# A change to a kernel

A Trainium2 kernel in raw Bass. Each change is traced through the code before it is run; then its result is given, and at the end why.

## The inputs

From the reference program:

~~~python
D_MODEL = 1024
BATCH = 1
SEQ = 256
DEPTH = 2
ATTN_HEADS = 8
ATTN_HEAD_DIM = 64
ATTN_WIDTH = ATTN_HEADS * ATTN_HEAD_DIM
IDX_HEADS = 4
IDX_HEAD_DIM = 64
MAX_TOPK = 256
Q_BLOCK = 128
HGRN_HEADS = 4
HGRN_KEY_DIM = 128
HGRN_VAL_DIM = 128
HGRN_F_WIDTH = HGRN_HEADS * HGRN_KEY_DIM
HGRN_WIDTH = HGRN_HEADS * HGRN_VAL_DIM
HGRN_CHUNK = 64
D_FF = -(-8 * D_MODEL // (3 * 256)) * 256
ROPE_THETA = 10000.0
EPS = 1e-6
IN_WIDTHS = (ATTN_WIDTH, ATTN_WIDTH, ATTN_WIDTH,
             IDX_HEADS * IDX_HEAD_DIM, IDX_HEAD_DIM, IDX_HEADS,
             HGRN_F_WIDTH, HGRN_F_WIDTH, HGRN_WIDTH, HGRN_WIDTH,
             D_MODEL, D_MODEL)
D_IN = sum(IN_WIDTHS)
DEPTH_2 = 1
D_MIX = D_MODEL
ATTN_WIDTH_2 = D_MIX // 2
HEAD_DIM = 64
N_HEADS = ATTN_WIDTH_2 // HEAD_DIM
CONV_WIDTH = D_MIX - ATTN_WIDTH_2
CONV_GROUPS = CONV_WIDTH // HEAD_DIM
CONV_K = 31
D_IN_2 = 3 * ATTN_WIDTH_2 + N_HEADS + 2 * CONV_WIDTH
D_FF_2 = int(math.ceil((8 * D_MODEL / 3) / 256) * 256)
def setup_inputs(seed=0):
    out = dict(first_inputs(seed))
    for name, value in second_inputs(seed + 1).items():
        if name != "x":
            out[name + "_2"] = value
    return out
def setup_inputs(seed=0):
    import zlib
    import numpy as np
    out = dict(_drawn_inputs(seed))
    spreads = {}
    factors = {'norm_mix': 4.07,
     'norm_ffn': 4.4,
     'q_norm': 8.0,
     'k_norm': 8.0,
     'hgrn_norm': 8.0,
     'hgrn_lower_bound': 6.234,
     'conv_b_2': 64.0,
     'conv_ln_g_2': 37.312,
     'conv_ln_b_2': 200.0,
     'mix_pre_g_2': 13.019,
     'mix_post_g_2': 34.224,
     'ffn_pre_g_2': 27.312,
     'ffn_post_g_2': 36.6,
     'ada_b_2': 4.0}
    for name, (base, spread) in spreads.items():
        noise = np.random.default_rng([zlib.crc32(name.encode()), seed]).standard_normal(out[name].shape)
        drawn = base * np.exp(spread * noise) if base else spread * noise
        out[name] = __import__('jax').numpy.asarray(drawn.astype(out[name].dtype))
    for name, factor in factors.items():
        out[name] = (out[name] * factor).astype(out[name].dtype)
    return out
~~~

## The kernel

This version passes the check below. Parts that the changes do not touch are left out, as marked.

~~~python
import math
from contextlib import ExitStack
import numpy as np
import concourse.bass as bass
from concourse import mybir
F32 = mybir.dt.float32
F32R = mybir.dt.float32r
I32 = mybir.dt.int32
U8 = mybir.dt.uint8
ALU = mybir.AluOpType
ACT = mybir.ActivationFunctionType
AX = mybir.AxisListType.X
P = 128
# ... lines 14 to 23 left out
FF = 2816
FS = FF // 256
# ... lines 26 to 34 left out
UC = 256
COLS = {}
for _name, _n in (("norm_mix", 16), ("norm_ffn", 16), ("hgrn_norm", 2), ("lb", 8), ("mix_pre", 8), ("mix_post", 8),
                  ("ffn_pre", 8), ("ffn_post", 8), ("ada_b", 48), ("conv_b", 4), ("ln_g", 4), ("ln_b", 4),
# ... lines 39 to 41 left out
CCOLS = {"ident": (0, 128), "vis": (128, 256), "inv": (384, 32), "eps": (416, 1)}
# ... lines 43 to 48 left out
def ffn_units(b):
    out = []
    for i in range(FS):
        out += [("gate", b, i, UC * i, UC), ("up", b, i, FF + UC * i, UC)]
        if i:
            out.append(("down", b, i - 1, 0, 0))
    out.append(("down", b, FS - 1, 0, 0))
    return out
def plan_units():
    units = []
    for b in range(2):
        units += [("tw", b, "ix" + str(j), W_IQ, UC + IKW) for j in range(2)]
        for name, w, kind, n in (("aq", W_AQ, "tw", 2), ("ak", W_AK, "tw", 2), ("av", W_AV, "tw", 2),
                                 ("hf", W_HF, "fm", 2), ("hq", W_HQ, "fm", 2), ("hg", W_HG, "fm", 2),
                                 ("ga", W_GA, "fm", 2), ("hi", W_HI, "tw", 2)):
            units += [(kind, b, name + str(j)) + ((w, 2 * UC) if kind == "tw" else (w + UC * j, UC)) for j in range(n)]
        units += [("fm", b, "ga" + str(j), W_GA + UC * j, UC) for j in (2, 3)]
        units += [("fm", b, "gb" + str(j), W_GB + UC * j, UC) for j in range(4)]
        units += [("merge", b, j, UC * j, UC) for j in range(4)]
        units += [("out", b, j, UC * j, UC) for j in range(4)]
        units += ffn_units(b)
    for name, w, kind in (("gate0", V_GATE, "fm"), ("val0", V_VAL, "fm"), ("f", V_F, "fm"),
                          ("q0", V_Q, "fm"), ("q1", V_Q + UC, "fm"), ("k0", V_K, "fm"), ("k1", V_K + UC, "fm"),
                          ("v0", V_V, "tm"), ("v1", V_V + UC, "tm"),
                          ("gate1", V_GATE + UC, "fm"), ("val1", V_VAL + UC, "fm")):
        units.append((kind, 2, name, w, UC if name != "f" else P))
    units += [("out", 2, j, UC * j, UC) for j in range(4)]
    units += ffn_units(2)
    return units
UNITS = plan_units()
U0 = {b: min(n for n, u in enumerate(UNITS) if u[1] == b) for b in range(3)}
# ... lines 80 to 88 stand in the diff
for _m in range(len(UNITS)):
    LANDED.append((LANDED[_m - RAW] if _m >= RAW else 0) + 16 * dmas_of(_m))
def scaled_after(u):
    return u[1] < 2 and (u[2] in ("ix0", "ix1", "aq0", "aq1", "ak0", "ak1") or u[0] in ("gate", "up") and u[2] < 2)
def shifted(u):
    return u[1] == 2 and (u[2] in ("gate0", "val0") or u[0] in ("gate", "up") and u[2] == 0)
def first_half(u):
    return u[0] == "tw" and u[2][-1] == "0"
def evac_engine(u):
    kind, b, name = u[:3]
    if kind == "up":
        return "gu"
    if kind == "merge" or (kind == "out" and b < 2) or (kind == "gate" and scaled_after(u)) or name in ("val0", "val1", "f") or shifted(u):
# ... lines 102 to 109 stand in the diff
            count[e] += 1
        if u[0] == "tw" and e:
            banks = out[-1][0]
            for x in banks:
# ... lines 114 to 119 stand in the diff
                bank = (bank + 1) % 4
# ... lines 121 to 128 stand in the diff
        return nc.alloc_sbuf_tensor_at(name, shape, dt, offset=base + int(off_kb * 1024))[:]
    raw = [at(f"raw{i}", [P, 2048], F32, 8 * i) for i in range(RAW)]
    wh = [at(f"w_hi{i}", [P, 2048], F32R, 48 + 8 * i) for i in range(SPL)]
    wl = [at(f"w_lo{i}", [P, 2048], F32R, 72 + 8 * i) for i in range(SPL)]
    xT = at("xT", [P, KC, T], F32, 96)
    hh = at("h_hi", [P, KC, T], F32R, 104)
    hl = at("h_lo", [P, KC, T], F32R, 112)
# ... lines 136 to 181 left out
    ada_sum = at("ada_sum", [P, ADA_LAYER, UC], F32, 128)
# ... lines 183 to 186 left out
    gu = at("gu", [P, 512], F32, 187)
# ... lines 188 to 200 left out
    def small(name, shape, dt=F32):
# ... lines 202 to 208 left out
    ones = small("ones", [P, P])
# ... lines 210 to 213 left out
    lbs = small("lower_bound", [P, 2, RH])
    oml = small("one_minus_lb", [P, 2, RH])
    iwh = small("iw_half", [P, NT, IH])
    top8 = small("top8", [P, 8])
    qss = small("qk_sumsq", [P, 2, NT * H])
    mx = small("row_max", [P, NT, H])
    den = small("row_sum", [P, NT, H])
# ... lines 221 to 226 stand in the diff
    ident = con[:, 0:P]
    vis = con[:, CCOLS["vis"][0]:CCOLS["vis"][0] + 256]
    inv = con[:, CCOLS["inv"][0]:CCOLS["inv"][0] + 32]
    eps = con[:, CCOLS["eps"][0]:CCOLS["eps"][0] + 1]
    def pc(name, i=0, n=1):
        o = COLS[name][0] + i
        return par[:, o:o + n]
    S = [nc.alloc_psum_tensor(f"stream{i}", [P, 512], F32)[:] for i in range(4)]
    A = [nc.alloc_psum_tensor(f"steps{i}", [P, 512], F32)[:] for i in range(4)]
    sem = nc.alloc_semaphore
    class Event:
        def __init__(self, name, n=1):
            self.sem, self.n, self.seen = sem(name), n, 0
        def at(self, b, i=0):
            return self.sem, b * self.n + i + 1
        def upto(self, b):
            return self.sem, (b + 1) * self.n
    class Lane:
        def __init__(self, name):
            self.sem, self.count, self.last = sem(name), 0, None
        def step(self):
            self.count += 1
            self.last = (self.sem, self.count)
            return self.sem, 1
        def mark(self, event):
            event.seen += 1
            self.last = (event.sem, event.seen)
            return event.sem, 1
    landed = [sem(f"raw_landed{i}") for i in range(RAW)]
    ada_landed = [sem(f"ada_landed{i}") for i in range(2)]
    split_hi, split_lo, unit_done = sem("split_hi"), sem("split_lo"), sem("unit_done")
    def lo_at(m):
        return split_lo, m + 1
    ada_summed, ada_done = sem("ada_summed"), sem("ada_done")
    evac = {"act": sem("evac_by_act"), "dve": sem("evac_by_dve")}
    x_in = [sem(f"x_in{j}") for j in range(4)]
    gains_in, par_in, out_done = sem("gains_in"), sem("params_in"), sem("out_done")
    ones_set, cact_set = Event("ones_set"), Event("cact_set")
    rope_arg, rope_trig, lb_exp, lb_set, lb_max = (Event(n) for n in ("rope_arg", "rope_trig", "lb_exp", "lb_set", "lb_max"))
    n_sq, n_ms, n_rs, n_hn, n_hi, n_lo = (Event(n, k) for n, k in (
        ("norm_squares", 4), ("norm_sum", 1), ("norm_rstd", 1), ("norm_out", 4), ("norm_hi", 4), ("norm_lo", 4)))
    n_fold, p_fold = Event("norm_squares_folded", 4), Event("post_squares_folded", 4)
    p_sq, p_ms, p_rs = Event("post_squares", 4), Event("post_sum"), Event("post_rstd")
    x_hi, x_lo, n_rt, rt_set = Event("x_gained_hi", 4), Event("x_gained_lo", 4), Event("rstd_turned"), Event("rstd_of_token_set")
    sg_silu, d_part = Event("gate_silu_set", 2), Event("down_part", 3)
# ... lines 272 to 280 stand in the diff
    s_mm, s_relu, s_used, s_sel = (Event(n, k) for n, k in (
        ("score_products", 2), ("score_relu", 2), ("relu_used", 2), ("selected", 2)))
    qk_sq, qk_ss, qk_rs, qk_rot, qk_t, qkT_set = (Event(n, k) for n, k in (
        ("qk_squares", 2), ("qk_sums", 2), ("qk_rstd", 2), ("qk_rotated", 2), ("qk_transposed", 4), ("qkT_set", 4)))
    a_lg, a_mx, a_ex, a_pt, a_pte, a_pv, a_y, a_yt, a_hi, a_lo = (Event(n, k) for n, k in (
        ("logits", 8), ("row_max_set", 2), ("probs_set", 2), ("probs_transposed", 6), ("probsT_set", 6),
        ("attended", 2), ("y_scaled", 2), ("y_transposed", 2), ("ya_hi_set", 2), ("ya_lo_set", 2)))
    r_k, r_m, r_lv, r_o, r_sq, r_var, r_rs, r_y, r_hi, r_lo, r_free, r_copy = (
        Event(n, k) for n, k in (
# ... lines 290 to 292 left out
    r_diag = Event("diagonals_taken", 2)
    g_sig = Event("gates_set", 2)
    g_mix, g_hi, g_lo = Event("mixed", 4), Event("mixed_hi", 4), Event("mixed_lo", 4)
    f_gu, f_hi, f_lo = Event("gu_set", FS), Event("gu_hi_set", FS), Event("gu_lo_set", FS)
    evac["gu"] = f_gu.sem
    c_diag, c_tap, c_pe = Event("diagonals_set", 4), Event("last_chunk_summed"), Event("last_chunk_set")
    c_rows = Event("cum_rows_set")
    c_f, c_cum, c_conv, c_ms, c_mu, c_cen, c_sq, c_var, c_rs, c_aff, c_act, c_hi, c_lo = (
        Event(n, k) for n, k in (
# ... lines 302 to 306 left out
    def unit(b, name):
        return next(m for m, u in enumerate(UNITS) if u[1] == b and u[2] == name and u[0] in ("tm", "tw", "fm"))
    def ncols(m):
        return {"down": UC, "merge": UC}.get(UNITS[m][0], UNITS[m][4])
    def held(m):
        return 2048 if UNITS[m][0] in ("down", "merge") else (4 if UNITS[m][0] == "tw" else KC) * ncols(m)
    def bank(m, i=0):
        return S[BANKS[m][0][i]]
    def evacuated(m):
        return evac[evac_engine(UNITS[m])], BANKS[m][2]
    HEAD_ORDER = (0, 2, 1, 3, 4, 6, 5, 7)
    conv_bank = bank(UOUT[2] + 3)
# ... lines 319 to 331 left out
    def load_ada(sp, i):
        b, j = i // ADA_LAYER, i % ADA_LAYER
# ... lines 334 to 336 left out
        if i >= 2:
            sp.wait_ge(ada_summed, i - 1)
        sp.dma_start(ada_raw[i % 2].rearrange("p (k n) -> p k n", n=UC), block_cols(a["ada_w_2"], 0, UC * i, UC))\
            .then_inc(ada_landed[i % 2], 16)
    def load(sp, m):
# ... lines 342 to 345 left out
        if kind == "merge":
            half = slot.rearrange("p (k n) -> p k n", n=UC)
# ... lines 348 to 353 left out
        else:
            src = {"tm": "w_in", "tw": "w_in", "fm": "w_in", "out": "w_out", "gate": "w_ffn_in", "up": "w_ffn_in"}[kind]
# ... lines 356 to 380 left out
    def _(pe):
# ... lines 382 to 386 left out
        def stream(count, before=None, between=None):
            for _ in range(count):
                m = cur[0]
                cur[0] += 1
                kind, b, name, _, _ = UNITS[m]
                w = ncols(m)
                n_k = {"down": 2, "tw": 4}.get(kind, KC)
                hi = wh[m % SPL][:, 0:held(m)]
                lo = wl[m % SPL][:, 0:held(m)]
                hi = hi.rearrange("p (k n) -> p k n", k=n_k)
                lo = lo.rearrange("p (k n) -> p k n", k=n_k)
# ... lines 398 to 405 stand in the diff
                def ready(k):
                    for x in wait.pop(k, ()):
                        pe.wait_ge(*x)
                if kind == "tm":
                    for t in range(NT):
                        ts = slice(P * t, P * t + P)
                        for k in range(KC):
                            ready(k)
                            dst = bank(m)[:, UC * t:UC * t + w]
# ... lines 415 to 417 left out
                elif kind == "tw":
                    k0 = 0 if first_half(UNITS[m]) else 4
                    for t in range(NT):
                        ts = slice(P * t, P * t + P)
                        for k in range(4):
                            ready(k0 + k)
                            dst = bank(m, t)[:, 0:w]
# ... lines 425 to 427 left out
                elif kind == "merge":
                    for half, (x_h, x_l) in enumerate(((ya_h, ya_l), (yh_h, yh_l))):
                        ready(4 * half)
                        for n in range(2):
                            for k in range(4):
                                ws = (slice(None), 4 * half + k, slice(P * n, P * n + P))
                                mm = three(bank(m, half)[:, T * n:T * n + T], hi[ws], lo[ws], x_h[:, k, :],
                                           x_l[:, k, :], k == 0, k == 3)
                elif kind == "down":
# ... lines 437 to 439 left out
                    for n in range(KC):
                        for k in range(2):
                            ws = (slice(None), k, slice(P * n, P * n + P))
                            mm = three(A[n // 2][:, T * (n % 2):T * (n % 2) + T], hi[ws], lo[ws], g_h[:, k, :],
                                       g_l[:, k, :], name == 0 and k == 0 and n % 2 == 0,
                                       name == FS - 1 and k == 1)
                        if name == FS - 1 and n in (1, 3, 5):
                            mm.then_inc(d_part.sem, 1)
                else:
                    for n in range(w // P):
                        for k in range(KC):
                            ready(k)
                            ws = (slice(None), k, slice(P * n, P * n + P))
                            x_h, x_l, kk = h_h, h_l, k
                            if kind == "out" and b == 2:
                                x_h, x_l, kk = (ya_h, ya_l, k) if k < 4 else (yc_h, yc_l, k - 4)
                            dst = bank(m, n)[:, 0:T + 2] if shifted(UNITS[m]) else bank(m)[:, T * n:T * n + T]
                            mm = three(dst, hi[ws], lo[ws], x_h[:, kk, :], x_l[:, kk, :], k == 0, k == KC - 1)
# ... lines 458 to 471 stand in the diff
                mm = pe.matmul(A[0][:, 0:T], ones, hn[:, 2 * j, :], start=j == 0, stop=j == 3)
            mm.then_inc(n_ms.sem, 1)
        def square_sum(ni, j):
            pe.wait_ge(*n_sq.at(ni, j))
            for k in (2 * j, 2 * j + 1):
                mm = pe.matmul(A[0][:, 0:T], ones, hn[:, k, :], start=k == 0, stop=k == KC - 1)
            if j == 3:
                mm.then_inc(n_ms.sem, 1)
        def post_sum(i):
            if i:
                pe.wait_ge(*y_copied.at(0, 0))
            for j in range(4):
                pe.wait_ge(*p_fold.at(i, j))
                mm = pe.matmul(A[0][:, 0:T], ones, hn[:, 2 * j, :], start=j == 0, stop=j == 3)
            mm.then_inc(p_ms.sem, 1)
        def normed(ni, pairs=range(4)):
            return {2 * j: [n_lo.at(ni, j)] for j in pairs}
        def gained(ni, pairs=range(4)):
            return {2 * j: [x_lo.at(ni, j)] for j in pairs}
        def transposes(dst_banks, src, ev, chunks):
            for c in range(chunks):
                for t in range(NT):
                    mm = pe.transpose(dst_banks[c // 2][:, T * (c % 2) + P * t:T * (c % 2) + P * t + P],
                                      src[:, t, P * c:P * c + P], ident)
                if c % 2 == 1 or chunks == 1:
                    mm.then_inc(ev.sem, 1)
        def attend(b, qt, free):
# ... lines 499 to 503 left out
            for n, h in enumerate(HEAD_ORDER):
# ... lines 505 to 513 left out
                if n % 2:
                    mm.then_inc(a_lg.sem, 1)
# ... lines 516 to 518 left out
            for h in range(H):
                for s in range(qt + 1):
                    mm = pe.transpose(B[n_t // 4][:, P * (n_t % 4):P * (n_t % 4) + P], pr[:, h, P * s:P * s + P], ident)
                    n_t += 1
                    if n_t % 4 == 0:
                        mm.then_inc(a_pt.sem, 1)
# ... lines 525 to 532 left out
            mm.then_inc(a_pv.sem, 1)
# ... lines 534 to 536 left out
            for c in range(4):
                mm = pe.transpose(dst[:, P * c:P * c + P], ytm[:, qt, P * c:P * c + P], ident)
            mm.then_inc(a_yt.sem, 1)
            yield
        def last_chunk():
            for e, c in BANKS[UOUT[2] + 3][1]:
                pe.wait_ge(evac[e], c)
# ... lines 544 to 548 left out
            mm.then_inc(c_tap.sem, 1)
        def out_block(m, k, n, x_h, x_l, kk):
# ... lines 551 to 553 left out
            return three(bank(m)[:, T * n:T * n + T], hi[ws], lo[ws], x_h[:, kk, :], x_l[:, kk, :], k == 0 and n == 0,
                         k == KC - 1)
        def first_outs():
# ... lines 557 to 559 left out
            for i in range(SPL):
                pe.wait_ge(*lo_at(m + i))
                for e, c in BANKS[m + i][1]:
                    pe.wait_ge(evac[e], c)
# ... lines 564 to 573 left out
        def feed_forward(b):
            if b == 2:
                pe.wait_ge(*sh_lo.at(1))
                stream(1, gained(5), between=lambda j: square_sum(5, j))
                stream(1)
                stream(3 * FS - 2, normed(5))
                return
            stream(1, gained(2 * b + 1))
            norm_sum(2 * b + 1)
# ... lines 583 to 589 stand in the diff
            norm_sum(ni)
            stream(1, gained(ni, (2, 3)))
            pe.wait_ge(*n_rs.at(ni))
            for t in range(NT):
# ... lines 594 to 601 stand in the diff
            for t in range(NT):
                mm = pe.transpose(A[2][:, P * t:P * t + P], ikr[:, t, :], ident)
            mm.then_inc(i_t.sem, 1)
            stream(1)
            pe.wait_ge(*iT_set.upto(b))
            for qt in range(NT):
                n_s = P * (qt + 1)
# ... lines 609 to 613 left out
                mm.then_inc(s_mm.sem, 1)
# ... lines 615 to 618 left out
            stream(1, normed(ni, (0, 1)))
            stream(1, normed(ni, (2, 3)))
# ... lines 621 to 647 left out
            for g in range(2):
# ... lines 649 to 652 left out
                mm.then_inc(r_lv.sem, 1)
            for i in range(8):
                stream(LEVEL_UNITS[i])
                for g in range(2):
# ... lines 657 to 664 left out
                    mm.then_inc(r_lv.sem, 1)
# ... lines 666 to 668 left out
            for c in range(RH):
# ... lines 670 to 676 left out
                if c % 2:
                    mm.then_inc(r_o.sem, 1)
            for i in range(2):
                pe.wait_ge(*r_sq.at(b, i))
                pe.matmul(A[i][:, :], ones, scr[:, 2 * i:2 * i + 2, :].rearrange("p c t -> p (c t)"), start=True,
                          stop=True).then_inc(r_var.sem, 1)
            stream(1)
            stream(1, {0: [a_lo.upto(b)], 4: [r_lo.at(b)]})
            stream(3)
            stream(1, {2 * j: [g_lo.at(b, j)] for j in range(4)})
            stream(3)
            feed_forward(b)
        pe.wait_ge(*ones_set.at(0))
        mixer(0)
        mixer(1)
# ... lines 692 to 698 stand in the diff
        first = attend(2, 0, [evacuated(unit(2, "k1"))])
        second = attend(2, 1, [a_pte.at(2, 1)])
        next(first)
        stream(1)
        next(first)
        stream(1)
        next(second)
# ... lines 706 to 714 left out
        for k in range(4):
            pe.wait_ge(*(c_pe if k == 3 else c_conv).at(0))
            mm = pe.matmul(conv_bank[:, T:2 * T], ones, cv[:, k, :], start=k == 0, stop=k == 3)
        mm.then_inc(c_ms.sem, 1)
        next(second)
        pe.wait_ge(*c_sq.at(0))
        for k in range(4):
            mm = pe.matmul(conv_bank[:, 0:T], ones, scr[:, k, :], start=k == 0, stop=k == 3)
        mm.then_inc(c_var.sem, 1)
# ... lines 724 to 730 left out
    def _(act):
        lane = Lane("act_lane")
# ... lines 733 to 748 left out
        def step():
            cur[0] += 1
# ... lines 751 to 758 left out
        def emptied():
            lane.last = (evac["act"], BANKS[here()][2])
            return evac["act"], 1
        def unit_in(m=None):
            act.wait_ge(unit_done, (here() if m is None else m) + 1)
        def b2(m):
            return bank(m).rearrange("p (c t) -> p c t", c=2)
# ... lines 766 to 771 left out
        def shift_hi(i):
            f(xs_h[:, :, T:T + 2], mod[:, 3 * i, :].unsqueeze(2).broadcast_to([P, KC, 2]), ACT.Copy).then_inc(*lane.mark(sh_hi))
# ... lines 774 to 785 left out
        def normed_hi(ni):
            for j in range(4):
# ... lines 788 to 790 left out
                else:
                    for k in (2 * j, 2 * j + 1):
                        ins = f(hh[:, k, :], hn[:, k, :], ACT.Identity, bias=mod[:, 3 * (ni - 4), k:k + 1])
                        ins.then_inc(*(lane.mark(n_hi) if k % 2 else lane.step()))
        def post(i, src):
            for j in range(4):
# ... lines 797 to 802 left out
                if ev:
                    lane.last = (ev[0], BANKS[UOUT[2] + j][2])
# ... lines 805 to 832 left out
        def feed_forward(b):
            if b == 2:
                rstd(rs, A[0][:, 0:T], D, n_ms.at(5), n_rs)
            for i in range(FS):
# ... lines 837 to 847 left out
                else:
# ... lines 849 to 851 left out
                    f(sg[i % 2], bank(here()), ACT.Silu).then_inc(*emptied())
# ... lines 853 to 856 left out
                f(gu_h[i % 2].rearrange("p c t -> p (c t)"), gu, ACT.Copy).then_inc(f_hi.sem, 1)
# ... lines 858 to 861 left out
        def wide_evac(dst, c=0):
            for t in range(NT):
                how = dict(scale=rs_t[:, t:t + 1]) if scaled_after(UNITS[here()]) else {}
                ins = f(dst[:, t, :], bank(here(), t)[:, c:c + dst.shape[2]], ACT.Copy, **how)
                ins.then_inc(*(emptied() if t == NT - 1 else lane.step()))
        def mixer(b, x_ready):
            gain_of = lambda k: pc("norm_mix", 8 * b + k)
# ... lines 869 to 894 left out
            for t in range(NT):
                f(iq[:, t, :], bank(here(), t)[:, 0:UC], ACT.Copy, scale=rs_t[:, t:t + 1]).then_inc(*lane.step())
            wide_evac(ikw[:, :, 0:IKW], UC)
            split_ahead()
            if b == 0:
                f(cact, pc("c", 0, 8), ACT.Silu).then_inc(*lane.mark(cact_set))
            for j in range(2):
# ... lines 902 to 905 left out
                else:
                    for i, (dst, src) in enumerate(((iqT.rearrange("p c t -> p (c t)"), A[1]), (ikT, A[2][:, 0:T]))):
# ... lines 908 to 1020 left out
            for j in range(4):
                step()
                act.wait_ge(*evacuated(UOUT[b] + j))
                gained_hi(2 * b + 1, lambda k: pc("norm_ffn", 8 * b + k), j)
# ... lines 1025 to 1032 left out
        act.wait_ge(*gains_set.at(0))
        shift_hi(0)
        for j in range(4):
            act.wait_ge(*x_new.at(1, j))
            gained_hi(4, lambda k: gain[:, 0, k:k + 1], j)
# ... lines 1038 to 1046 left out
        def diagonals(n):
            for j in range(8 * n, min(8 * n + 8, CONV_K)):
                o = COLS["conv_w"][0] + CONV_K * 3 + j
                ins = f(diag[j], ident, ACT.Copy, scale=par[:, o:o + 1])
# ... lines 1051 to 1053 left out
        shifted_in(sgate, here(), ACT.Sigmoid, v_sig)
        tick(2)
        act.preload_act_table_set("natural_log_exp_and_others")
        unit_in()
        z = bank(here())[0:8, 0:T]
        bf = pc("b_f")[0:8, :]
        f(lfa, z, ACT.Abs, bias=bf).then_inc(*lane.step())
        act.wait_ge(*lane.last)
# ... lines 1062 to 1068 stand in the diff
                tick()
                unit_in()
                for n in range(2):
                    ins = f(dst[0:DH, 4 * j + n:4 * j + 4:2, :], b2(here())[DH * n:DH * n + DH], ACT.Copy)
                    ins.then_inc(*(emptied() if n else lane.step()))
                if i and j:
                    act.wait_ge(*n_lo.upto(4))
                diagonals(2 * i + j)
# ... lines 1077 to 1082 left out
        for j in range(2):
            tick()
            unit_in()
            f(v[:, :, UC * j:UC * j + UC], b2(here()), ACT.Copy).then_inc(*emptied())
# ... lines 1087 to 1094 left out
        f(cv[:, 3, :], conv_bank[:, 0:T], ACT.Identity, bias=pc("conv_b", 3)).then_inc(*lane.mark(c_pe))
# ... lines 1096 to 1103 left out
        for c in range(4):
            act.wait_ge(*c_aff.at(0, c))
            f(cv[:, c, :], cv[:, c, :], ACT.Silu, bias=pc("ln_b", c)).then_inc(*lane.mark(c_act))
            act.wait_ge(*lane.last)
            f(yc_h[:, c, :], cv[:, c, :], ACT.Copy).then_inc(*lane.mark(c_hi))
        post(0, lambda j: (b2(UOUT[2] + j), (unit_done, UOUT[2] + j + 1), (evac["act"], 1)))
        act.wait_ge(*gains_set.at(1))
        shift_hi(1)
        for j in range(4):
            act.wait_ge(*x2_new.at(0, j))
            gained_hi(5, lambda k: gain[:, 1, k:k + 1], j)
# ... lines 1115 to 1120 left out
    def _(dve):
        lane = Lane("dve_lane")
        cur = [0]
        tt, ts_, stt = dve.tensor_tensor, dve.tensor_scalar, dve.scalar_tensor_tensor
# ... lines 1125 to 1134 left out
        def step():
            cur[0] += 1
# ... lines 1137 to 1146 left out
        def emptied():
            lane.last = (evac["dve"], BANKS[here()][2])
            return evac["dve"], 1
        def fold(j, squares, done):
            dve.wait_ge(*squares)
            tt(hn[:, 2 * j, :], hn[:, 2 * j, :], hn[:, 2 * j + 1, :], ALU.add).then_inc(*lane.mark(done))
        def shift_lo(i):
            dve.wait_ge(*sh_hi.at(i))
            tt(xs_l[:, :, T:T + 2], mod[:, 3 * i, :].unsqueeze(2).broadcast_to([P, KC, 2]),
               xs_h[:, :, T:T + 2].bitcast(F32), ALU.subtract).then_inc(*lane.mark(sh_lo))
        def shifted_evac(dst, i, done):
            unit_in()
            for c in range(2):
                tt(dst[:, c, :], bank(here(), c)[:, 0:T], rs, ALU.mult).then_inc(*lane.step())
            for c in range(2):
                ins = dve.tensor_copy(sbias[:, i, c:c + 1], bank(here(), c)[:, T:T + 1])
# ... lines 1163 to 1172 left out
        def scaled_evac(dst):
            unit_in()
            tt(dst, bank(here()).rearrange("p (c t) -> p c t", c=2), rs.unsqueeze(1).broadcast_to([P, 2, T]), ALU.mult)\
                .then_inc(*emptied())
        def normalise(ni, g, shift=None):
            def low(j):
                dve.wait_ge(*n_hi.at(ni, j))
                if shift:
                    for k in (2 * j, 2 * j + 1):
                        ins = stt(hl[:, k, :], hn[:, k, :], shift(k), hh[:, k, :].bitcast(F32), ALU.add, ALU.subtract)
                        ins.then_inc(*(lane.mark(n_lo) if k % 2 else lane.step()))
                    return
                tt(hl[:, 2 * j:2 * j + 2, :], hn[:, 2 * j:2 * j + 2, :], hh[:, 2 * j:2 * j + 2, :].bitcast(F32),
                   ALU.subtract).then_inc(*lane.mark(n_lo))
            dve.wait_ge(*n_rs.at(ni))
            for k in range(KC):
                ins = stt(hn[:, k, :], xT[:, k, :], g(k), rs, ALU.mult, ALU.mult)
                ins.then_inc(*(lane.mark(n_hn) if k % 2 else lane.step()))
# ... lines 1191 to 1201 stand in the diff
            s = sin.unsqueeze(2).broadcast_to([P, NT, n, DH])
            tt(rt[:, :, :, 0:32], xs[:, :, :, 32:64], s[:, :, :, 0:32], ALU.mult).then_inc(*lane.step())
            tt(rt[:, :, :, 32:64], xs[:, :, :, 0:32], s[:, :, :, 32:64], ALU.mult).then_inc(*lane.step())
            dve.wait_ge(*lane.last)
            tt(xs, xs, c, ALU.mult).then_inc(*lane.step())
            dve.wait_ge(*lane.last)
            return xs, rt
        def qk(b, i, x):
            dve.wait_ge(*qk_sq.at(b, i))
            dve.tensor_reduce(qss[:, i, :], qsq.rearrange("p t (h d) -> p (t h) d", h=H), AX, ALU.add).then_inc(*lane.mark(qk_ss))
            xs, rt = rotate(x, H, tcos[:, i], tsin[:, i])
            tt(x, x, rot, ALU.add).then_inc(*lane.step())
# ... lines 1214 to 1217 left out
        def select(b, qt):
# ... lines 1219 to 1222 left out
            for h in range(IH):
                w = iwh[:, qt, h:h + 1]
                if h == 0:
                    ts_(sc, rel[:, h, 0:n_s], w, None, ALU.mult).then_inc(*lane.step())
                else:
                    dve.wait_ge(*lane.last)
                    ins = stt(sc, rel[:, h, 0:n_s], w, sc, ALU.mult, ALU.add)
                    ins.then_inc(*lane.mark(s_used)) if h == IH - 1 else ins.then_inc(*lane.step())
            dve.wait_ge(*lane.last)
            stt(sc, seen, -NEG, sc, ALU.add, ALU.add).then_inc(*lane.step())
# ... lines 1233 to 1240 left out
            ts_(sel[:, qt, 0:n_s], sc, TAKEN, None, ALU.is_equal).then_inc(*lane.step())
            dve.wait_ge(*lane.last)
            stt(sel[:, qt, 0:n_s], sel[:, qt, 0:n_s], -NEG, seen, ALU.mult, ALU.add).then_inc(*lane.mark(s_sel))
            yield
        def attend(b, qt, bias):
# ... lines 1246 to 1249 left out
            for n, h in enumerate(HEAD_ORDER):
# ... lines 1251 to 1254 left out
                dve.tensor_tensor_reduce(pr[:, h, 0:n_s], logit_bank(B, h)[:, 0:n_s], bias,
                                            1.0, TAKEN, ALU.add, ALU.max, mx[:, qt, h:h + 1]).then_inc(*lane.step())
            dve.wait_ge(*lane.last)
            ts_(mx[:, qt, :], mx[:, qt, :], -SCALE, None, ALU.mult).then_inc(*lane.mark(a_mx))
# ... lines 1259 to 1293 left out
        def sum_ada(i):
            dve.wait_ge(ada_landed[i % 2], 16 * (i // 2 + 1))
            w = ada_raw[i % 2].rearrange("p (k n) -> p k n", n=UC)
            acc = ada_sum[:, i % ADA_LAYER, :]
            ts_(acc, w[:, 0, :], cact[:, 0:1], None, ALU.mult).then_inc(*lane.step())
            for k in range(1, KC):
                dve.wait_ge(*lane.last)
                ins = stt(acc, w[:, k, :], cact[:, k:k + 1], acc, ALU.mult, ALU.add)
                ins.then_inc(*(lane.step() if k < KC - 1 else (ada_summed, 1)))
        def feed_forward(b):
# ... lines 1304 to 1310 stand in the diff
                shift = shifted(UNITS[here()])
                if shift:
                    dve.wait_ge(*n_rs.at(5))
                    shifted_evac(sg[i].rearrange("p (c t) -> p c t", c=2), 0, True)
                    normalise(5, lambda k: gain[:, 1, k:k + 1], lambda k: mod[:, 3, k:k + 1])
                if late:
                    if i == 0:
                        dve.wait_ge(*n_rs.at(2 * b + 1))
                    scaled_evac(sg[i % 2].rearrange("p (c t) -> p c t", c=2))
                    if i == 0:
                        normalise(2 * b + 1, lambda k: pc("norm_ffn", 8 * b + k))
# ... lines 1322 to 1327 left out
                elif not shift:
                    dve.wait_ge(evac["act"], BANKS[here() - 1][2])
# ... lines 1330 to 1333 left out
                if shift:
                    g3 = gu.rearrange("p (c t) -> p c t", c=2)
# ... lines 1336 to 1338 left out
                    for c in range(2):
                        ins = stt(g3[:, c, :], g3[:, c, :], sbias[:, 1, c:c + 1], sg[i][:, T * c:T * c + T], ALU.add, ALU.mult)
                        ins.then_inc(*(lane.mark(f_gu) if c else lane.step()))
                else:
                    tt(gu, bank(here()), sg[i % 2], ALU.mult).then_inc(*lane.mark(f_gu))
                dve.wait_ge(*f_hi.at(b, i))
                if i >= 2:
# ... lines 1346 to 1351 stand in the diff
                if i:
                    tick()
            step()
        def mixer(b):
            if b == 0:
                for j in range(4):
                    gained_lo(0, lambda k: pc("norm_mix", k), j)
# ... lines 1359 to 1375 left out
            tt(xs, xs, rt, ALU.add).then_inc(*lane.mark(i_rot))
            ts_(iwh, ikw[:, :, DH:IKW], IH ** -0.5, None, ALU.mult).then_inc(*lane.step())
            dve.wait_ge(*lane.last)
            xs, rt = rotate(ikw[:, :, 0:DH], 1, cosT, sinT)
            tt(ikr[:, :, 0:DH], ikw[:, :, 0:DH], rot[:, :, 0:DH], ALU.add).then_inc(*lane.step())
            tt(ikr[:, :, DH:P], ikw[:, :, 0:DH], rot[:, :, 0:DH], ALU.add).then_inc(*lane.mark(i_rot))
            dve.wait_ge(*lane.last)
            split_ahead()
            normalise(2 * b, lambda k: pc("norm_mix", 8 * b + k))
# ... lines 1385 to 1396 stand in the diff
                pass
            tick()
            second = select(b, 1)
            next(second)
            tick()
            dve.wait_ge(*lane.last)
            qk(b, 1, k_tm)
# ... lines 1404 to 1415 left out
            for c in range(RH):
                ts_(scr[:, c, :], scr[:, c, :], oml[:, b, c:c + 1], lbs[:, b, c:c + 1], ALU.mult, ALU.add).then_inc(*lane.step())
                ins = ts_(hk[:, c, :], hk[:, c, :], oml[:, b, c:c + 1], None, ALU.mult)
# ... lines 1419 to 1438 left out
            for g in range(2):
                dve.wait_ge(*r_lv.at(b, g))
                tt(AT[:, 2 * g:2 * g + 2, 0:3:2, :], pair_bank(-1, g),
                   ident.unsqueeze(1).unsqueeze(1).broadcast_to([P, 2, NT, P]), ALU.mult).then_inc(*lane.mark(r_diag))
# ... lines 1443 to 1454 left out
            for i in range(2):
                dve.wait_ge(*r_rs.at(b, i))
                for c in range(2 * i, 2 * i + 2):
                    stt(scr[:, c, :], A[2 + i][:, T * (c % 2):T * (c % 2) + T], pc("hgrn_norm", b),
# ... lines 1459 to 1465 left out
            for j in range(4):
# ... lines 1467 to 1471 left out
                tt(mixa[j % 2], bank(here(), 0), ga[:, gs, :].rearrange("p c t -> p (c t)"), ALU.mult).then_inc(*lane.step())
                dve.wait_ge(*lane.last)
                tt(mixb, bank(here(), 1), gb[:, gs, :].rearrange("p c t -> p (c t)"), ALU.mult).then_inc(*emptied())
                dve.wait_ge(*lane.last)
                tt(mixa[j % 2], mixa[j % 2], mixb, ALU.add).then_inc(*lane.mark(g_mix))
# ... lines 1477 to 1480 left out
            for j in range(4):
# ... lines 1482 to 1484 left out
                tt(x, bank(here()), x, ALU.add).then_inc(*emptied())
                gained_lo(2 * b + 1, lambda k: pc("norm_ffn", 8 * b + k), j)
# ... lines 1487 to 1491 left out
            next_gain = (lambda k: gain[:, 0, k:k + 1]) if b else (lambda k: pc("norm_mix", 8 + k))
            for j in range(4):
# ... lines 1494 to 1498 left out
                tt(x, A[j], x, ALU.add).then_inc(*lane.mark(x_new))
# ... lines 1500 to 1504 left out
        def post(i, g):
            dve.wait_ge(*p_rs.at(i))
            for c in range(KC):
# ... lines 1508 to 1510 left out
                if c % 2:
                    dve.wait_ge(*lane.last)
                    x = xT[:, c - 1:c + 1, :]
                    tt(x, x, ytmp, ALU.add).then_inc(*lane.mark(x2_new))
                    if i == 0 and c > 1:
                        gained_lo(5, lambda k: gain[:, 1, k:k + 1], c // 2 - 1)
        def setup_lb():
            b0, b1 = pc("lb", 0, 4), pc("lb", 4, 4)
# ... lines 1519 to 1524 left out
            tt(lbt[:, 2, :], lbt[:, 0, :], lbt[:, 1, :], ALU.add).then_inc(*lane.step())
# ... lines 1526 to 1531 left out
            tt(lbt[:, 3, :], lbt[:, 0, :], lbt[:, 1, :], ALU.add).then_inc(*lane.step())
# ... lines 1533 to 1536 left out
            ts_(oml, lbs, -1.0, 1.0, ALU.mult, ALU.add).then_inc(*lane.mark(lb_set))
        def setup_rope():
            two_pi, parts = 2 * math.pi, []
            rest = two_pi
            for shift in (5, 13, 21):
                p_ = math.floor(rest * 2 ** shift) / 2 ** shift
                parts.append(p_)
                rest -= p_
            parts.append(float(np.float32(rest)))
# ... lines 1546 to 1549 left out
            for t in range(NT):
                ts_(ang[:, t, :], inv, posf[:, t:t + 1], None, ALU.mult).then_inc(*lane.step())
            for i, (dst, turn, add) in enumerate(((sinT[:, :, 32:64], 0.0, 0.0), (cosT[:, :, 0:32], 0.25, math.pi / 2))):
                k, r = rope_w[:, 1 + 2 * i], rope_w[:, 2 + 2 * i]
                dve.wait_ge(*lane.last)
                ts_(k, ang, 1 / two_pi, turn, ALU.mult, ALU.add).then_inc(*lane.step())
                dve.wait_ge(*lane.last)
                ts_(k, k, magic, magic, ALU.add, ALU.subtract).then_inc(*lane.step())
                src = ang
                for p_ in parts:
                    dve.wait_ge(*lane.last)
                    stt(r, k, -p_, src, ALU.mult, ALU.add).then_inc(*lane.step())
                    src = r
                dve.wait_ge(*lane.last)
                ts_(r, r, add, math.pi * (1 - 1e-7), ALU.add, ALU.min).then_inc(*lane.step())
                dve.wait_ge(*lane.last)
                ins = ts_(dst, r, -math.pi * (1 - 1e-7), None, ALU.max)
                ins.then_inc(*lane.mark(rope_arg)) if i else ins.then_inc(*lane.step())
        def setup_tables():
            dve.wait_ge(*rope_trig.at(0))
            dve.tensor_copy(cosT[:, :, 32:64], cosT[:, :, 0:32]).then_inc(*lane.step())
            ts_(sinT[:, :, 0:32], sinT[:, :, 32:64], -1.0, None, ALU.mult).then_inc(*lane.step())
            dve.wait_ge(*lane.last)
        dve.memset(ones, 1.0).then_inc(*lane.mark(ones_set))
        dve.wait_ge(gains_in, 16)
        mixer(0)
        mixer(1)
        step()
        dve.wait_ge(*n_rs.at(4))
# ... lines 1579 to 1593 stand in the diff
                    o = COLS["conv_w"][0] + CONV_K * c + j
                    w, src = par[:, o:o + 1], upad[:, c, j:j + T]
                    if j == 0:
                        ts_(cv[:, c, :], src, w, pc("conv_b", c), ALU.mult, ALU.add).then_inc(*lane.step())
                    else:
                        dve.wait_ge(lane.sem, lane.count + 1 - len(chunks))
                        ins = stt(cv[:, c, :], src, w, cv[:, c, :], ALU.mult, ALU.add)
                        ins.then_inc(*(lane.mark(c_conv) if j == CONV_K - 1 and c == 2 else lane.step()))
# ... lines 1602 to 1605 left out
        for c in range(2):
            stt(upad[:, c, CONV_K - 1:PADW], cv[:, 2 + c, :], sbias[:, 1, c:c + 1], sgate[:, c, :], ALU.add, ALU.mult)\
# ... lines 1608 to 1614 left out
        ts_(lfm, bank(m)[0:8, 0:T], pc("b_f")[0:8, :], 0.0, ALU.add, ALU.min).then_inc(*emptied())
# ... lines 1616 to 1618 left out
        for t in range(NT):
            s = slice(P * t, P * t + P)
            dve.tensor_tensor_scan(lfa[:, s], ones[0:8, :], lfm[:, s], lfa[:, P * t - 1:P * t] if t else 0.0,
                                      ALU.mult, ALU.add).then_inc(*(lane.mark(c_cum) if t else lane.step()))
# ... lines 1623 to 1643 left out
        tt(upad[:, 2:4, CONV_K - 1:PADW], bank(here()).rearrange("p (c t) -> p c t", c=2), sgate, ALU.mult)\
# ... lines 1645 to 1654 left out
        for c in range(4):
            stt(cv[:, c, :], cv[:, c, :], pc("ln_g", c), rs, ALU.mult, ALU.mult).then_inc(*lane.mark(c_aff))
# ... lines 1657 to 1664 left out
        post(0, lambda c: gain[:, 2, c:c + 1])
        gained_lo(5, lambda k: gain[:, 1, k:k + 1], 3)
# ... lines 1667 to 1670 left out
        post(1, lambda c: gain[:, 3, c:c + 1])
    ctx.close()
def _params(i):
    def cols(x):
# ... lines 1675 to 1678 left out
    parts = [cols(i[n]) for n in ("norm_mix", "norm_ffn", "hgrn_norm", "hgrn_lower_bound", "mix_pre_g_2",
# ... lines 1680 to 1682 left out
def _constants():
# ... lines 1684 to 1691 left out
    for n, h in enumerate(LEVELS):
# ... lines 1693 to 1720 left out
~~~

## The check

Each version is built for the chip and then run in the instruction-level simulator with its race detector on. The run must end, and the outputs must be finite and agree with the reference within bounds. A version can fail by a data race, a semaphore race, a deadlock, NaN or inf, wrong values, a read of memory that it has not written, or a refusal by the build. The simulator fills memory that was never written with NaN and refuses most reads of bytes that still belong to an earlier tile.

## Change 1, to the kernel above

~~~diff
--- before.py
+++ after.py
@@ -80,9 +80,10 @@
 UOUT = {b: min(n for n, u in enumerate(UNITS) if u[:2] == ("out", b)) for b in range(3)}
 UFF = {b: min(n for n, u in enumerate(UNITS) if u[:2] == ("gate", b)) for b in range(3)}
 ADA_LAYER = 12
-ADA_STEP = (1, 2, 3, 4, 5, 5, 6, 7, 8, 9, 9, 10)
+ADA_STEP = (1, 2, 3, 4, 5, 5, 6, 7, 7, 8, 8, 9)
+ADA_GROUPS = [[j for j in range(ADA_LAYER) if ADA_STEP[j] == i] for i in sorted(set(ADA_STEP))]
 ADA_AFTER = {UFF[b] + n: ADA_LAYER * b + j for b in range(2)
-             for j, n in enumerate((3, 6, 11, 14, 17, 20, 23, 24, 26, 29, 32, 35))}
+             for j, n in enumerate((3, 6, 11, 14, 17, 20, 23, 25, 27, 30, 31, 34))}
 def dmas_of(m):
     return 2 if UNITS[m][0] == "merge" else 1
 LANDED = []
@@ -102,8 +103,11 @@
         return "dve"
     return None if kind == "down" or first_half(u) else "act"
 def plan_banks():
-    count, bank, last, out = {"act": 0, "dve": 0, "gu": 0}, 0, {}, []
+    count, bank, last, out, free_at = {"act": 0, "dve": 0, "gu": 0}, 0, {}, [], []
     for u in UNITS:
+        if u[0] == "gate" and u[1] < 2 and u[2] == 0:
+            free_at.append(last[3])
+            last[3] = ("mod", len(ADA_GROUPS) * (u[1] + 1))
         e = evac_engine(u)
         banks, free = [], []
         if e:
@@ -114,6 +118,8 @@
                 last[x] = (e, count[e])
         elif e or first_half(u):
             for _ in range(2 if u[0] in ("merge", "tw") or shifted(u) else 1):
+                if bank == 3 and u[0] in ("gate", "up") and u[1] < 2:
+                    bank = 0
                 banks.append(bank)
                 if bank in last:
                     free.append(last[bank])
@@ -121,8 +127,8 @@
             for x in banks if e else []:
                 last[x] = (e, count[e])
         out.append((banks, free, count[e] if e else 0))
-    return out
-BANKS = plan_banks()
+    return out, free_at
+BANKS, MOD_FREE = plan_banks()
 def build(nc, a, out):
     base = (nc.sbuf_base + 31) // 32 * 32
     def at(name, shape, dt, off_kb):
@@ -221,6 +227,8 @@
     cact = small("c_act", [P, KC])
     mod = small("mod", [P, 6, KC])
     gain = small("gain2", [P, 4, KC])
+    flat_mod = mod.rearrange("p j c -> p (j c)")
+    mod_term = at("modulation_term", [P, 4, P], F32, 142)
     rs_t = small("rstd_of_token", [P, NT])
     sbias = at("shift_product", [P, 2, 2], F32, 146)
     assert top[0] <= nc.sbuf_usable_end, top[0] - nc.sbuf_usable_end
@@ -272,9 +280,8 @@
     x_new = Event("x_updated", 4)
     y_copied = Event("y2_copied", 4)
     x2_new = Event("x2_updated", 4)
-    ada_out = Event("ada_evacuated")
-    ada_unit = (U0[1] + 4, U0[2] + 2)
-    ada_bank = [BANKS[m][0][0] for m in ada_unit]
+    ada_read = Event("modulation_read", len(ADA_GROUPS))
+    evac["mod"] = ada_read.sem
     gains_set = Event("gains_set")
     sh_hi, sh_lo, v_sig, g_silu = (Event(n) for n in ("shift_hi", "shift_lo", "value_gate_set", "shifted_silu_set"))
     i_rot, i_t, iT_set = Event("index_rotated", 2), Event("index_transposed", 2), Event("index_T_set", 2)
@@ -398,8 +405,6 @@
                 pe.wait_ge(*lo_at(m))
                 for e, c in BANKS[m][1]:
                     pe.wait_ge(evac[e], c)
-                if m in ada_unit:
-                    pe.wait_ge(*ada_out.at(0, b - 1))
                 wait = dict(before or {})
                 before = None
                 h_h, h_l = (xg_h, xg_l) if scaled_after(UNITS[m]) else (xs_h, xs_l) if shifted(UNITS[m]) else (hh, hl)
@@ -458,14 +463,14 @@
                             if between and n == 0 and k % 2:
                                 between(k // 2)
                 mm.then_inc(unit_done, 1)
-        def modulation(b):
-            for e, c in BANKS[ada_unit[b]][1]:
-                pe.wait_ge(evac[e], c)
-            pe.wait_ge(ada_summed, ADA_LAYER * (b + 1))
-            for j in range(2 * ADA_LAYER):
-                mm = pe.matmul(S[ada_bank[b]][:, j:j + 1], ada_sum[:, j // 2, P * (j % 2):P * (j % 2) + P], ones[:, 0:1],
-                               start=True, stop=True)
-            mm.then_inc(ada_done, 1)
+        def modulation(b, g):
+            if g == 0:
+                pe.wait_ge(evac[MOD_FREE[b][0]], MOD_FREE[b][1])
+            if b or g:
+                pe.wait_ge(ada_read.sem, len(ADA_GROUPS) * b + g)
+            for n, j in enumerate(ADA_GROUPS[g]):
+                pe.wait_ge(ada_summed, ADA_LAYER * b + j + 1)
+                pe.matmul(S[3][:, UC * n:UC * n + UC], ones, ada_sum[:, j, :], start=True, stop=True).then_inc(ada_done, 1)
         def norm_sum(ni):
             for j in range(4):
                 pe.wait_ge(*n_fold.at(ni, j))
@@ -583,7 +588,14 @@
             stream(1)
             pe.wait_ge(*n_rs.at(2 * b + 1))
             stream(3)
-            stream(3 * FS - 5, normed(2 * b + 1))
+            before = normed(2 * b + 1)
+            for i in range(2, FS):
+                stream(1, before)
+                before = None
+                if i - 1 in ADA_STEP:
+                    modulation(b, sorted(set(ADA_STEP)).index(i - 1))
+                stream(2)
+            stream(1)
         def mixer(b):
             ni = 2 * b
             stream(1, gained(ni, (0, 1)))
@@ -594,8 +606,6 @@
                 mm = pe.transpose(A[3][:, P * t:P * t + P], rs[:, P * t:P * t + P], ident)
             mm.then_inc(n_rt.sem, 1)
             stream(1)
-            if b == 1:
-                modulation(0)
             pe.wait_ge(*i_rot.at(b, 0))
             transposes([A[1]], iq, i_t, 2)
             pe.wait_ge(*i_rot.at(b, 1))
@@ -692,7 +702,6 @@
         pe.wait_ge(*sh_lo.at(0))
         stream(1, gained(4))
         norm_sum(4)
-        modulation(1)
         stream(1)
         stream(5, normed(4))
         pe.wait_ge(*c_rows.at(0))
@@ -1062,7 +1071,7 @@
         f(lfa, lfa, ACT.Exp, scale=-1.0).then_inc(*lane.step())
         act.wait_ge(*lane.last)
         f(lfa, lfa, ACT.Ln, bias=1.0).then_inc(*lane.mark(c_f))
-        act.wait_ge(ada_done, 2)
+        act.wait_ge(ada_done, 2 * ADA_LAYER)
         f(qa[DH:DH + H], ident[DH:DH + H, DH:DH + H].unsqueeze(2).broadcast_to([H, H, T]), ACT.Copy).then_inc(*lane.step())
         for i, dst in enumerate((qa, ka)):
             for j in range(2):
@@ -1191,11 +1200,29 @@
                 if k % 2 and k > 1:
                     low(k // 2 - 1)
             low(3)
-        def modulation(b):
-            n = 2 * ADA_LAYER
-            dve.wait_ge(ada_done, b + 1)
-            flat = mod.rearrange("p j c -> p (j c)")[:, n * b:n * b + n]
-            tt(flat, S[ada_bank[b]][:, 0:n], pc("ada_b", n * b, n), ALU.add).then_inc(*lane.mark(ada_out))
+        def modulation(b, g):
+            for n, j in enumerate(ADA_GROUPS[g]):
+                dve.wait_ge(ada_done, ADA_LAYER * b + j + 1)
+                for c in range(2):
+                    col = 2 * (ADA_LAYER * b + j) + c
+                    dve.tensor_tensor_reduce(mod_term[:, 2 * n + c], S[3][:, UC * n + P * c:UC * n + P * c + P], ident, 1.0, 0.0, ALU.mult,
+                                             ALU.add, flat_mod[:, col:col + 1]).then_inc(*lane.step())
+            dve.wait_ge(*lane.last)
+            n = 2 * len(ADA_GROUPS[g])
+            cols = flat_mod[:, 2 * (ADA_LAYER * b + ADA_GROUPS[g][0]):][:, 0:n]
+            tt(cols, cols, pc("ada_b", 2 * (ADA_LAYER * b + ADA_GROUPS[g][0]), n), ALU.add).then_inc(*lane.mark(ada_read))
+        def gains(b):
+            dve.wait_ge(*lane.last)
+            if b == 0:
+                ts_(gain[:, 0, :], mod[:, 1, :], 1.0, None, ALU.add).then_inc(*lane.step())
+                dve.wait_ge(*lane.last)
+                tt(gain[:, 0, :], gain[:, 0, :], pc("mix_pre", 0, 8), ALU.mult).then_inc(*lane.mark(gains_set))
+                return
+            ts_(gain[:, 1, :], mod[:, 4, :], 1.0, None, ALU.add).then_inc(*lane.step())
+            tt(gain[:, 2, :], mod[:, 2, :], pc("mix_post", 0, 8), ALU.mult).then_inc(*lane.step())
+            tt(gain[:, 3, :], mod[:, 5, :], pc("ffn_post", 0, 8), ALU.mult).then_inc(*lane.step())
+            dve.wait_ge(*lane.last)
+            tt(gain[:, 1, :], gain[:, 1, :], pc("ffn_pre", 0, 8), ALU.mult).then_inc(*lane.mark(gains_set))
         def rotate(x, n, cos, sin):
             xs, rt = heads(x, n), heads(rot[:, :, 0:n * DH], n)
             c = cos.unsqueeze(2).broadcast_to([P, NT, n, DH])
@@ -1304,7 +1331,7 @@
             if b < 2:
                 dve.wait_ge(*cact_set.at(0))
             if b == 1:
-                dve.wait_ge(ada_done, 1)
+                dve.wait_ge(ada_done, ADA_LAYER)
             for i in range(FS):
                 tick()
                 late = scaled_after(UNITS[here()])
@@ -1346,6 +1373,10 @@
                     dve.wait_ge(unit_done, UFF[b] + 3 * (i - 2) + 5)
                 tt(gu_l[i % 2].rearrange("p c t -> p (c t)"), gu,
                           gu_h[i % 2].rearrange("p c t -> p (c t)").bitcast(F32), ALU.subtract).then_inc(*lane.mark(f_lo))
+                if b < 2 and i - 1 in ADA_STEP:
+                    modulation(b, sorted(set(ADA_STEP)).index(i - 1))
+                    if i - 1 == ADA_STEP[-1]:
+                        gains(b)
                 for j in range(ADA_LAYER if b < 2 else 0):
                     if ADA_STEP[j] == i:
                         sum_ada(ADA_LAYER * b + j)
@@ -1385,12 +1416,6 @@
             if b == 0:
                 setup_lb()
                 dve.tensor_copy(msk.rearrange("p l n -> p (l n)"), mskf).then_inc(*lane.step())
-            else:
-                modulation(0)
-                dve.wait_ge(*lane.last)
-                ts_(gain[:, 0, :], mod[:, 1, :], 1.0, None, ALU.add).then_inc(*lane.step())
-                dve.wait_ge(*lane.last)
-                tt(gain[:, 0, :], gain[:, 0, :], pc("mix_pre", 0, 8), ALU.mult).then_inc(*lane.mark(gains_set))
             tick(2)
             qk(b, 0, q_tm)
             for _ in select(b, 0):
@@ -1579,15 +1604,8 @@
         shifted_evac(sgate, 0, True)
         normalise(4, lambda k: gain[:, 0, k:k + 1], lambda k: mod[:, 0, k:k + 1])
         split_ahead()
-        modulation(1)
         dve.memset(upad[:, :, 0:CONV_K - 1], 0.0).then_inc(*lane.step())
         ts_(vis, vis, -NEG, None, ALU.add).then_inc(*lane.step())
-        dve.wait_ge(ada_out.sem, 2)
-        ts_(gain[:, 1, :], mod[:, 4, :], 1.0, None, ALU.add).then_inc(*lane.step())
-        tt(gain[:, 2, :], mod[:, 2, :], pc("mix_post", 0, 8), ALU.mult).then_inc(*lane.step())
-        tt(gain[:, 3, :], mod[:, 5, :], pc("ffn_post", 0, 8), ALU.mult).then_inc(*lane.step())
-        dve.wait_ge(*lane.last)
-        tt(gain[:, 1, :], gain[:, 1, :], pc("ffn_pre", 0, 8), ALU.mult).then_inc(*lane.mark(gains_set))
         def conv(taps, chunks):
             for j in taps:
                 for c in chunks:
~~~

### Trace

1. Hunks in order.
 - `ADA_STEP`, `ADA_GROUPS`, `ADA_AFTER`: new sum steps and load points.
 - `plan_banks`: reserves S[3] for b < 2 feed-forwards and returns `MOD_FREE`.
 - Allocations: `flat_mod`, and `mod_term` [P,4,128] F32 at 142 KiB.
 - Events: `ada_out`, `ada_unit`, `ada_bank` go; `ada_read` (9 per layer) arrives as `evac["mod"]`.
 - PE: the `ada_unit` wait goes, `modulation(b, g)` is rewritten, the feed_forward stream is split, and two calls are removed.
 - ACT: `ada_done` threshold 2 becomes 24.
 - DVE: `modulation`, `gains`, the `ada_done` wait of 12, the calls in feed_forward, and removals in mixer(1) and the third layer.

2. Groups. Steps 1..9 give [0],[1],[2],[3],[4,5],[6],[7,8],[9,10],[11]: nine groups, contiguous, at most two members. Two members need 512 columns of S[3], exactly one bank, and mod_term slots 0..3. Both fit.

3. PE stream count, FS = 11. For i = 1 to 10, units inside the block are gate_i = 3i-1, up_i = 3i, down_{i-1} = 3i+1; with gate0, up0 and down10 there are 33 in all. PE runs 1+1+3 = 5 (through down0), then nine trips of 1+2, then one: 5+27+1 = 33. At i=2 it runs gate2, modulation g=0, up2, down1. At i=10 it runs gate10, g=8, up10, down9, and then down10. The count closes.

4. Can PE and DVE block each other? PE at i waits `ada_summed` for step i-1, which DVE gives at the end of its iteration i-1. That iteration needs up_{i-1}, already streamed. PE also waits `ada_read` >= 9b+g, marked by DVE in iteration i-1 after f_lo(i-1); the same holds. DVE in iteration i waits `ada_done` from matmuls that PE issues before up_i. For b=1, g=0 the wait is 9, which layer 0 has given. No cycle here.

5. Loads feeding the sums. `load_ada` waits `ada_summed` >= i-1, so buffer i%2 was read. j=8 (n=27) waits for j=6, summed at step 6, and is needed at step 7. j=9 (n=30) waits for j=7, summed first at step 7. j=10 (n=31) waits for j=8, also step 7, and is needed at step 8. j=11 (n=34) waits for j=9, step 8, and is needed at step 9. These hold by themselves.

6. Is SP able to reach unit n in time? raw fills 0..48 KiB in 8 KiB slots, so RAW = 6, and load 31 reuses unit 25's slot while load 34 reuses unit 28's. DVE stands at up8 = 24 and up9 = 27 when the sums are needed. So the split must be at least one unit ahead of the unit in hand. The old largest distance was 5; it is now 7. The body of `split_ahead` is left out. Three hi/lo slots exist (SPL = 3: 48..72 and 72..96), and `first_outs` waits for SPL units split together, which is consistent with splits running two or three ahead. PE has finished unit 25 by the time DVE uses up9, so slot 28%3 is free. The printed lines show no stall, but the margin cannot be read fully.

7. Bank plan. At gate0, `last[3]` goes to MOD_FREE and becomes ("mod", 9(b+1)). Gate and up skip 3, so they rotate over 0,1,2. If gate0 takes 0: up0 1, gate1 2, up1 0 (after gate0's evacuation), gate2 1 (after up0's f_gu), up2 2 (after gate1's), gate3 0 (after up1's f_gu). Each waits on work two iterations back or an earlier gate; no wait points forward. Downs use A. The first later unit landing on bank 3 inherits ("mod", 9 or 18) and waits `evac["mod"]`, through stream or first_outs. The third layer keeps the cyclic rule, so `conv_bank` still follows from BANKS.

8. Does a group of two produce a bank conflict? Matmul n=0 increments `ada_done` and matmul n=1 then writes the other half of S[3]. DVE waiting only for the first would read the bank during the second write; the Trainium skill's PSUM page makes same-bank overlap a collision whatever the columns. But DVE's modulation stands after f_lo(i), which needs up_i's product. PE issues up_i after both matmuls, and the TensorE page says matmuls complete in program order. So both writes are finished before the first DVE read. The next group's write waits `ada_read`, marked by the bias add that follows `dve.wait_ge(*lane.last)` over all reduces.

9. Values. `pe.matmul(S[3][...], ones, ada_sum[:, j, :], start=True, stop=True)` puts the partition sum of column x in every row. Multiplying by `ident` and adding along 128 columns leaves row p with column 128c+p. Column 2(12b+j)+c matches the old `ada_sum[:, j // 2, P * (j % 2)...]`. The second start in the bank clears written-bits, not data, and nothing accumulates. The argument order (out, in0, in1, 1.0, 0.0, mult, add, accum) matches the row-max call. One input is in PSUM and one in SBUF, output in SBUF: legal. Matmul operands are both F32, and `ada_sum[:, j, :]` has 256 columns.

10. Bias and gains. `cols` is n columns from 2(12b+first), and `pc("ada_b", ...)` uses the same start. The groups' column counts n sum to 24 per layer. `gains(0)` needs mod[:,1], columns 8..15, in layer 0. `gains(1)` needs mod 2, 4, 5: all written after layer 1. It runs in iteration 10, i-1 = 9 = ADA_STEP[-1]. `gains_set` reaches 1 and 2, as ACT waits. ACT reads mod[:,0] and mod[:,3] only after these.

11. ada_sum reuse: DVE at b=1 waits `ada_done` 12, all layer 0 matmuls. ACT waits 24 before `qa`. The deleted DVE wait on `ada_done` in the third layer is covered by DVE's wait for 24 in iteration 10.

12. Removed `lane.last` wait after `memset(upad...)` and the `vis` update. Does a read of the padding lose its order? The conv reads `upad[:, c, j:j+T]` only after later stt writes into the same tile, and waiting on those, on DVE's strict FIFO, covers the earlier memset. The waiting line itself is left out. `vis` is used much later, after many DVE waits. In mixer(1), `qk` begins with its own event wait, so no producer went with the deleted block.

13. mod_term: 4·128·4 = 2048 bytes, 142..144 KiB. ada_sum is 12·256·4 = 12 KiB, 128..140; sbias starts at 146. Neither overlaps. Other tiles near 142 are left out, so their lifetimes cannot be checked. The reduce output is never read back, so only an overwritten live tile could matter. Users in the next mixer come after `x_new`, which DVE marks after its feed_forward.

14. Weighing. No fault follows from the printed lines. The riskiest new access is DVE's read of S[3] while a two-member group could still be written; PE issuing `modulation` before `stream(2)`, with DVE behind up_i's gu, closes it. Remaining doubt is the unseen occupants of 142 KiB and the split distance of step 6. The forecast is a pass.

Verdict before the run: it passes the check (chance of passing: 80 in 100).

### Result

The version passed the check. It also gave the right result on a Trainium2 chip.

## Why change 1 passed

A near version failed with a data race:

~~~text
RaceCondition: Single-core race (core 0)
WRITE(modulation_term_187) without proper synchronization with prior op WRITE(modulation_term_187) which is DVE instruction #340, but this WRITE is only synchronized with DVE instructions through #338.
Prior Instruction I-11909 : DVE TENSOR_TENSOR_REDUCE wait:S[ada_done]>=1 out=[dt.float32@modulation_term_187_set:[[128, 128], [1, 128]], dt.float32@mod_185_set:[[48, 128], [1, 1]]] in=[dt.float32@stream3_set:[[512, 128], [1, 128]], dt.float32@consts_169_set:[[417, 128], [1, 128]], 0, 1] isa_opcode=174 verify=True op_name=TENSOR_TENSOR_REDUCE rd1_en=True subdim=0 shape=CustomDveShape.TTSS imm2=0.0 row=2 perf_max=0 stateful=False 
[cut]
~~~

From that version to this one:

~~~diff
--- before.py
+++ after.py
@@ -229,5 +229,5 @@
     gain = small("gain2", [P, 4, KC])
     flat_mod = mod.rearrange("p j c -> p (j c)")
-    mod_term = at("modulation_term", [P, P], F32, 142)
+    mod_term = at("modulation_term", [P, 4, P], F32, 142)
     rs_t = small("rstd_of_token", [P, NT])
     sbias = at("shift_product", [P, 2, 2], F32, 146)
@@ -471,5 +471,5 @@
             for n, j in enumerate(ADA_GROUPS[g]):
                 pe.wait_ge(ada_summed, ADA_LAYER * b + j + 1)
-                pe.matmul(S[3][:, UC * n:UC * n + UC], ones, ada_sum[:, j, :], start=n == 0, stop=True).then_inc(ada_done, 1)
+                pe.matmul(S[3][:, UC * n:UC * n + UC], ones, ada_sum[:, j, :], start=True, stop=True).then_inc(ada_done, 1)
         def norm_sum(ni):
             for j in range(4):
@@ -1206,5 +1206,5 @@
                 for c in range(2):
                     col = 2 * (ADA_LAYER * b + j) + c
-                    dve.tensor_tensor_reduce(mod_term, S[3][:, UC * n + P * c:UC * n + P * c + P], ident, 1.0, 0.0, ALU.mult,
+                    dve.tensor_tensor_reduce(mod_term[:, 2 * n + c], S[3][:, UC * n + P * c:UC * n + P * c + P], ident, 1.0, 0.0, ALU.mult,
                                              ALU.add, flat_mod[:, col:col + 1]).then_inc(*lane.step())
             dve.wait_ge(*lane.last)
~~~

The easiest place to break was the scratch output of the reduces in DVE `modulation(b, g)`. A group issues two or four `tensor_tensor_reduce` instructions with no DVE completion wait between them. Each writes a full 128-column product besides its `flat_mod` column.

Here the output is `mod_term[:, 2 * n + c]` in a [P, 4, P] tile. With n and c each 0 or 1, the slots are 0 to 3, so no two reduces of a group share bytes. `dve.wait_ge(*lane.last)` after the loops waits for the last reduce before the bias add and the next group's reuse of the slots.

The near version gave every reduce one [P, P] `mod_term`. Its message names two WRITEs to `modulation_term`. The prior one is DVE #340, waiting `ada_done` >= 1, so b = 0 and j = 0; the later write is synchronized only through #338. The part of the message shown does not name the later instruction; by the code it is the c = 1 reduce of the same j, since group 0 holds only j = 0 and the `lane.last` wait orders every later group.

The deciding rule comes from the message: DVE issue order alone does not order two writes to the same bytes, even bytes that nothing reads. The VectorE page agrees in kind: its DRAIN does not make a same-engine read-after-write safe. Whether the near version's overlap harms a chip is not run.

The trace in hindsight. The forecast was right, but no step tested the order of the reduces' own scratch writes, the hazard the near version met. Step 2's "mod_term slots 0..3" holds the deciding fact without drawing it, and step 8 cites the `lane.last` wait only for S[3].

Step 13 is false: "The reduce output is never read back, so only an overwritten live tile could matter." Two unordered reduces writing the same slot matter too; the four slots prevent it.

Steps 6, 12 and 13 rested on left-out lines (`split_ahead`, the conv wait, the tiles near 142 KiB). The pass settles the open doubts on split distance and neighbouring tiles for this version. No second fault was named.

To carry over. When a change adds back-to-back VectorE reduces that also write a full elementwise output, check that each has its own scratch bytes or that a completion wait separates them, even if that output is never read.
